# A change to a kernel

A Trainium2 kernel in Tile. Each change is traced through the code before it is run; then its result is given, and at the end why.

## The inputs

From the reference program:

~~~python
D_MODEL = 1024
BATCH = 1
SEQ = 512
DEPTH = 1
GRID_W = 64
CTX_LEN = 256
ATTN_HEADS = 8
ATTN_KV_HEADS = 2
ATTN_HEAD_DIM = 64
ATTN_WINDOW = 128
ATTN_BLOCK = 128
ROPE_BASE = 10000.0
ROPE_PAIRS = ATTN_HEAD_DIM // 4
DN_HEADS = 4
DN_HEAD_DIM = 128
DN_CONV = 5
DN_CHUNK = 64
PEER_HEADS = 8
PEER_KEYS = 128
PEER_EXPERTS = PEER_KEYS * PEER_KEYS
PEER_KEY_DIM = 128
PEER_KEY_HALF = PEER_KEY_DIM // 2
PEER_TOPK = 16
PEER_BLOCK = 128
RMS_EPS = 1e-6
L2_EPS = 1e-6
ATTN_Q = ATTN_HEADS * ATTN_HEAD_DIM
ATTN_KV = ATTN_KV_HEADS * ATTN_HEAD_DIM
DN_WIDTH = DN_HEADS * DN_HEAD_DIM
IN_SPLITS = (ATTN_Q, ATTN_KV, ATTN_KV, 3 * DN_WIDTH, DN_WIDTH, DN_HEADS, DN_HEADS, DN_HEADS, DN_HEADS, 2 * D_MODEL)
IN_COLS = sum(IN_SPLITS)
F32 = jnp.float32
kernel_name = 'hybrid_diffusion_swa_deltanet_peer'
_drawn_inputs = setup_inputs
def setup_inputs(seed: int = 0) -> dict:
    key = jax.random.key(seed)
    ks = jax.random.split(key, 26)
    D = D_MODEL
    L = DEPTH
    nrm = lambda k, shape, scale: jax.random.normal(k, shape, F32) * scale
    def a_log(k):
        return jnp.log(jax.random.uniform(k, (L, DN_HEADS), F32, 1.0, 16.0))
    def dt_bias(k):
        dt = jnp.exp(jax.random.uniform(k, (L, DN_HEADS), F32, math.log(1e-3), math.log(1e-1)))
        return dt + jnp.log(-jnp.expm1(-dt))
    return {
        'x': nrm(ks[0], (BATCH, SEQ, D), 1.0),
        'c': nrm(ks[1], (BATCH, D), 1.0),
        'ctx': nrm(ks[2], (BATCH, CTX_LEN, D), 1.0),
        'c_ctx': nrm(ks[3], (D,), 1.0),
        'w_ada': nrm(ks[4], (L, D, 6 * D), 0.5 * D ** -0.5),
        'b_ada': nrm(ks[5], (L, 6 * D), 0.01),
        'norm_mix': 1.0 + nrm(ks[6], (L, D), 0.01),
        'norm_ffn': 1.0 + nrm(ks[7], (L, D), 0.01),
        'w_in': nrm(ks[8], (L, D, IN_COLS), D ** -0.5),
        'b_gate': nrm(ks[9], (L, 2 * D), 0.01),
        'attn_sink': nrm(ks[10], (L, ATTN_HEADS), 0.5),
        'dn_conv': nrm(ks[11], (L, DN_CONV, 3 * DN_WIDTH), DN_CONV ** -0.5),
        'dn_a_log_f': a_log(ks[12]),
        'dn_dt_bias_f': dt_bias(ks[13]),
        'dn_a_log_b': a_log(ks[14]),
        'dn_dt_bias_b': dt_bias(ks[15]),
        'dn_norm': 1.0 + nrm(ks[16], (L, DN_HEAD_DIM), 0.01),
        'w_br_attn': nrm(ks[17], (L, ATTN_Q, D), ATTN_Q ** -0.5),
        'w_br_dn': nrm(ks[18], (L, DN_WIDTH, D), DN_WIDTH ** -0.5),
        'w_out': nrm(ks[19], (L, D, D), D ** -0.5),
        'peer_wq': nrm(ks[20], (L, D, PEER_HEADS * PEER_KEY_DIM), D ** -0.5),
        'peer_keys': nrm(ks[21], (L, PEER_HEADS, 2, PEER_KEYS, PEER_KEY_HALF), PEER_KEY_HALF ** -0.5),
        'peer_u': nrm(ks[22], (L, PEER_EXPERTS, D), D ** -0.5),
        'peer_v': nrm(ks[23], (L, PEER_EXPERTS, D), PEER_HEADS ** -0.5),
        'final_norm': 1.0 + nrm(ks[24], (D,), 0.01),
    }
def setup_inputs(seed=0):
    import zlib
    import numpy as np
    out = dict(_drawn_inputs(seed))
    spreads = {}
    factors = {'ctx': 3.492,
     'b_ada': 6.116,
     'norm_mix': 8.0,
     'norm_ffn': 64.0,
     'b_gate': 36.795,
     'attn_sink': 8.0,
     'dn_a_log_f': 4.188,
     'dn_dt_bias_f': 2.874,
     'dn_dt_bias_b': 57.973,
     'dn_norm': 39.514,
     'final_norm': 31.562,
     'dn_a_log_b': 8.0}
    for name, (base, spread) in spreads.items():
        noise = np.random.default_rng([zlib.crc32(name.encode()), seed]).standard_normal(out[name].shape)
        drawn = base * np.exp(spread * noise) if base else spread * noise
        out[name] = jnp.asarray(drawn.astype(out[name].dtype))
    for name, factor in factors.items():
        out[name] = (out[name] * factor).astype(out[name].dtype)
    return out
~~~

## The kernel

This version passes the check below. Parts that the changes do not touch are left out, as marked.

~~~python
import math
from contextlib import ExitStack
import numpy as np
import concourse.bass as bass
import concourse.tile as tile
from concourse import mybir
from concourse._compat import with_exitstack
F32 = mybir.dt.float32
F32R = mybir.dt.float32r
BF = mybir.dt.bfloat16
I32 = mybir.dt.int32
U32 = mybir.dt.uint32
# ... lines 13 to 15 left out
PSUM = bass.MemoryType.PSUM
P = 128
D = 1024
KC = D // P
SEQ = 512
CTX = 256
NTB = (SEQ + CTX) // P
NLB = SEQ // P
T = SEQ + CTX
EPS = 1e-6
BIG = 1e30
HEADS = 8
KEYS = 128
TOPK = 16
STAIR = [16, 8, 5, 4, 3, 2, 2, 2]
NCAND = sum(STAIR) + 8
GMIN = -200.0
ATT_STEPS = 3
# ... lines 34 to 39 stand in the diff
LEVELS = [16, 32, 64]
C_BD = 4
C_LV = 5
C_ROT = C_LV + len(LEVELS)
NCONST = C_ROT + 1
BASE = 16
def consts_np():
    i = np.arange(P)
    blocks = [np.eye(P)]
    blocks.append((i[:, None] <= i[None, :]) * 1.0)
    blocks.append((i[:, None] >= i[None, :]) * 1.0)
    blocks.append(np.broadcast_to(i[None, :] * 1.0, (P, P)))
    blocks.append((i[:, None] // BASE == i[None, :] // BASE) * 1.0)
    for s in LEVELS:
        same2 = (i[:, None] // (2 * s)) == (i[None, :] // (2 * s))
        diff = (i[:, None] // s) != (i[None, :] // s)
        blocks.append((same2 & diff) * 1.0)
# ... lines 57 to 61 left out
    blocks.append(rot)
# ... lines 63 to 76 left out
def body(ctx: ExitStack, tc: tile.TileContext, I, out, dbg=lambda *a: None):
    nc = tc.nc
    V, S, G, PE, SP = nc.vector, nc.scalar, nc.gpsimd, nc.tensor, nc.sync
    cp = ctx.enter_context(tc.tile_pool(name="cp", bufs=1))
    def const(shape, name, dt=F32):
        return cp.tile(shape, dt, name=name, tag=name)
    dram = ctx.enter_context(tc.tile_pool(name="dram", bufs=1, space=bass.MemoryType.DRAM))
    wp = ctx.enter_context(tc.tile_pool(name="wp", bufs=1))
    mp = ctx.enter_context(tc.tile_pool(name="mp", bufs=1))
    mq_cm = tc.tile_pool(name="mq", bufs=1)
    mq = mq_cm.__enter__()
    def mqt(shape, name, dt=F32, tag=None):
        return mq.tile(shape, dt, name=name, tag=tag or name)
    mh_cm = tc.tile_pool(name="mh", bufs=1)
    mh = mh_cm.__enter__()
    ods = mp.tile([P, 2, 4, SEQ], F32, name="ods", tag="ods")
    od = ods[:, 0].rearrange("p l (h f) -> p l h f", f=P)
    mid = mp.tile([P, 8, SEQ], F32, name="mid", tag="oT")
    def raw_tile():
        return wp.tile([P, D], F32, name="w_raw", tag="w_raw", bufs=4)
    def split(raw, lo_eng=None, view=lambda a: a):
        hi = wp.tile([P, D], F32R, name="w_hi", tag="w_hi", bufs=3)
        lo = wp.tile([P, D], F32R, name="w_lo", tag="w_lo", bufs=3)
        S.copy(hi, raw)
        (lo_eng or G).tensor_tensor(lo, raw, hi.bitcast(F32), op=ALU.subtract)
        return hi, lo
    def mm3(o, lh, ll, rh, rl, start, stop):
# ... lines 104 to 116 stand in the diff
    r = 0
    vofs = {}
    for nm, src, n in (("c", I["c"][0], 8), ("c_ctx", I["c_ctx"], 8), ("b_ada", I["b_ada"][0], 48),
                       ("norm_mix", I["norm_mix"][0], 8), ("b_gate", I["b_gate"][0], 16), ("dn_norm", I["dn_norm"][0], 1)):
        S.dma_start(vrows[r:r + n], src.rearrange("(n f) -> n f", f=P))
        vofs[nm] = (r, r + n)
        r += n
    nvr = r
    SP.dma_start(cst[:, 0:1], ci[:, 0:1])
    ident = cst[:, C_ID]
    iota = cst[:, C_IOTA]
    xs3 = [mqt([P, 3, D], "x3", tag=t) for t in ("ktm", "vtm")]
    xs = [xs3[i // 3][:, i % 3] for i in range(NTB)]
    wada = []
    def load_wada():
        half, k = divmod(len(wada), KC)
        w = raw_tile()
        SP.dma_start(w, I["w_ada"][0, k * P:(k + 1) * P, half * 1024:(half + 1) * 1024])
        wada.append(w)
    load_wada()
    for tb in range(NTB):
        src = I["ctx"][0, tb * P:(tb + 1) * P] if tb < 2 else I["x"][0, (tb - 2) * P:(tb - 1) * P]
        SP.dma_start(xs[tb], src)
# ... lines 140 to 147 left out
    pt = psum()
# ... lines 149 to 152 left out
    hnorm = const([P, 1], "hnorm")
# ... lines 154 to 157 left out
    scol = const([P, KC, 2], "scol")
    S.activation(scol.rearrange("p k j -> p j k"), vcol[:, 0:16].rearrange("p (j k) -> p j k", j=2), AF.Silu)
    ssum = const([P, NTB], "ssum")
    for tb in range(NTB):
        junk = cv.tile([P, D], F32, name="junk", tag="junk", bufs=1)
        S.activation(junk, xs[tb], AF.Square, accum_out=ssum[:, tb:tb + 1])
    V.tensor_scalar(ssum, ssum, 1.0 / D, EPS, op0=ALU.mult, op1=ALU.add)
    S.activation(ssum, ssum, AF.Sqrt)
    V.reciprocal(ssum, ssum)
    for tb in range(NTB):
        V.tensor_scalar(xs[tb], xs[tb], ssum[:, tb:tb + 1], None, op0=ALU.mult)
    xT = [mqt([P, KC, 256], "xT", tag="qT"), ma.tile([P, KC, 256], F32, name="xT", tag="qTa"),
          ods[:, 1].rearrange("p c f -> p (c f)").rearrange("p (k f) -> p k f", k=KC)]
    n = 0
    for k in range(KC):
        for i in range(3):
            if i % 2 == 0:
                pt = psum()
            o = (i % 2) * 256
            for j in range(2):
                PE.transpose(pt[:, o + j * P:o + (j + 1) * P], xs[2 * i + j][:, k * P:(k + 1) * P], ident)
            (S.copy if n % 2 else V.tensor_copy)(xT[i][:, k], pt[:, o:o + 256])
            n += 1
    acol = const([P, 2, 16], "acol")
    pa_ = psum()
    i = 0
    for half in range(2):
        pts = [psum() for _ in range(2)]
        for k in range(KC):
            if i >= len(wada):
                load_wada()
            w = wada[i]
            i += 1
            for j in range(2):
                PE.matmul(pts[j][:2, :], scol[:, k, :], w[:, j * 512:(j + 1) * 512], start=(k == 0), stop=(k == KC - 1))
        arow = cv.tile([2, D], F32, name="arow", tag="junk", bufs=1)
        for j in range(2):
            V.tensor_copy(arow[:, j * 512:(j + 1) * 512], pts[j][:2, :])
        for n in range(8):
            PE.transpose(pa_[:, 2 * (8 * half + n):2 * (8 * half + n) + 2], arow[:, n * P:(n + 1) * P], ident[:2, :2])
    pv = pa_[:, :32].rearrange("p (n j) -> p j n", j=2)
    b0 = vofs["b_ada"][0]
    for j in range(2):
        V.tensor_tensor(acol[:, j], pv[:, j], vcol[:, b0:b0 + 16], op=ALU.add)
        V.scalar_tensor_tensor(acol[:, j, 8:16], acol[:, j, 8:16], 1.0, vc("norm_mix"), op0=ALU.add, op1=ALU.mult)
    dbg("acol", acol)
    last_load = [None]
    def load_w(cols, src=None):
        src = I["w_in"][0] if src is None else src
        raw = raw_tile()
        rv = raw.rearrange("p (k f) -> p k f", f=P)
        o = 0
        for c0, w in cols:
            last_load[0] = SP.dma_start(rv[:, :, o:o + w], src[:, c0:c0 + w].rearrange("(k p) f -> p k f", p=P))
            o += w
        if o < P:
            hi = wp.tile([P, D], F32R, name="w_hi", tag="w_hi", bufs=3)
            lo = wp.tile([P, D], F32R, name="w_lo", tag="w_lo", bufs=3)
# ... lines 216 to 219 left out
        hi, lo = split(raw)
# ... lines 221 to 233 left out
    for k in range(KC):
        for i in range(3):
            j = 1 if i == 0 else 0
            hi, lo = (a[:, k] for a in hC) if i == 0 else (a[:, k, (i - 1) * 256:i * 256] for a in hL)
# ... lines 238 to 252 left out
    pt = psum()
# ... lines 254 to 256 left out
    def proj_cm(o, w, x, n=P):
        hi, lo = w
        for k in range(KC):
            mm3(o, hi[:, k, :n], lo[:, k, :n], x[0][:, k], x[1][:, k], k == 0, k == KC - 1)
    ktm = mqt([P, 4, NTB, P], "ktm")
    vtm = mqt([P, 4, NTB, P], "vtm")
    qT = mqt([P, 4, SEQ], "qT")
    kTa = ma.tile([P, T], F32, name="kTa", tag="kTa")
    va = ma.tile([P, NTB, P], F32, name="va", tag="va")
    qTa = ma.tile([P, 4, SEQ], F32, name="qTa", tag="qTa")
    gab = const([P, NTB, 16], "gab")
    kss = const([P, 4, NTB], "kss")
    qss = const([P, 4, NLB], "qss")
    gates = dram.tile([20, P, SEQ], F32, name="gates")
    def s5(name):
        return cv.tile([P, SEQ], F32, name=name, tag="s5", bufs=3)
# ... lines 273 to 276 left out
    def silu(o, x):
        n = x.shape[-1]
        t = mid[:, 6:8].rearrange("p a f -> p (a f)")[:, :n]
        S.activation(t, x, AF.Tanh)
        V.scalar_tensor_tensor(o, t, 1.0, x, op0=ALU.add, op1=ALU.mult)
    def to_token_major(tmp, n, dst):
        for tbs in (range(0, 4), range(4, 6)):
            pt = psum()
            for i, tb in enumerate(tbs):
                PE.transpose(pt[:, i * n:(i + 1) * n], tmp[:n, tb * P:(tb + 1) * P], ident[:n, :n])
            V.tensor_copy(dst[:, tbs[0]:tbs[0] + len(tbs)], pt[:, :len(tbs) * n].rearrange("p (t f) -> p t f", f=n))
# ... lines 288 to 297 stand in the diff
            pin = cv.tile([P, T + 8], F32, name="pin", tag="pin", bufs=2)
            G.memset(pin[:, 0:2], 0.0)
            G.memset(pin[:, CTX + 2:CTX + 6], 0.0)
            G.memset(pin[:, T + 6:T + 8], 0.0)
            S.copy(pin[:, CTX + 6:CTX + 6 + SEQ], pl)
            if both:
                S.copy(pin[:, 2:2 + CTX], pc[:, :CTX])
                co = cv.tile([P, T], F32, name="co", tag="co", bufs=2)
                conv(pin, 0, CTX, wcol, co[:, :CTX])
                conv(pin, CTX + 4, SEQ, wcol, co[:, CTX:])
                silu(co, co)
                yield
                dst = ktm if kind == "k" else vtm
                to_token_major(co, P, dst[:, i])
                if kind == "k":
                    for tb in range(NTB):
                        junk = cv.tile([P, P], F32, name="jk", tag="jk", bufs=2)
                        S.activation(junk, ktm[:, i, tb], AF.Square, accum_out=kss[:, i, tb:tb + 1])
            else:
                co = s5("coq")
                conv(pin, CTX + 4, SEQ, wcol, co)
                silu(qT[:, i], co)
# ... lines 320 to 348 left out
    g, beta, Gc, nG, eG, etail, gt, nbe = (ct[n] for n in ("g", "beta", "Gc", "nG", "eG", "etail", "gt", "nbe"))
# ... lines 350 to 357 left out
        V.tensor_scalar(rk, kss, EPS, None, op0=ALU.add)
        S.activation(rk, rk, AF.Sqrt)
        V.reciprocal(rk, rk)
        V.tensor_scalar(rq, qss, EPS, None, op0=ALU.add)
# ... lines 362 to 378 left out
        V.tensor_scalar(z, e, 2.0, None, op0=ALU.add)
        V.reciprocal(z, z)
        V.tensor_tensor(z, z, e, op=ALU.mult)
        V.tensor_tensor(z2, z, z, op=ALU.mult)
# ... lines 383 to 386 left out
        V.tensor_tensor(pol, pol, z, op=ALU.mult)
        V.tensor_scalar(xa, xa, 0.0, None, op0=ALU.max)
        V.scalar_tensor_tensor(xa, pol, 2.0, xa, op0=ALU.mult, op1=ALU.add)
        V.scalar_tensor_tensor(g, xa, -1.0, ealog[:, None, :].to_broadcast(U8), op0=ALU.mult, op1=ALU.mult)
        dbg("g", g)
        V.tensor_scalar(g, g, GMIN, None, op0=ALU.max)
        S.activation(beta, gab[:, :, 8:16], AF.Exp, scale=-1.0)
        V.tensor_scalar(beta, beta, 1.0, None, op0=ALU.add)
# ... lines 395 to 397 left out
        pt = psum()
# ... lines 399 to 410 left out
    oTd = dram.tile([P, 4, SEQ], F32, name="oTd")
# ... lines 412 to 416 left out
    def attention(l):
        po = psum("o")
# ... lines 419 to 425 left out
    def att_group(l, gk, po):
# ... lines 427 to 432 left out
        for c0 in (0, 2):
# ... lines 434 to 436 left out
            pc = psum("s")
# ... lines 438 to 468 left out
            for i in range(len(groups) + 1):
                if i < len(groups):
                    b0, b1 = groups[i]
# ... lines 472 to 478 left out
                if i:
                    b0, b1 = groups[i - 1]
# ... lines 481 to 487 left out
    def step(gens, n=1):
        for x in list(gens[:n]):
            if next(x, "end") == "end":
                gens.remove(x)
    att = [chain(*[attention(l) for l in range(NLB)])]
    pending = []
    for i in range(NP1 + 1):
        wq_.append(load_w(GROUPS[i + AHEAD][2]))
        todo, pending = pending, []
        if i < NP1:
            gen = group(*GROUPS[i][:2], wq_[i])
            next(gen)
            pending.append(gen)
            if GROUPS[i][0] == "v" and GROUPS[i][1] == 0:
                gen = decays()
                next(gen)
                pending.append(gen)
        for gen in todo:
            next(gen, None)
        if i > 6:
            for _ in range(ATT_STEPS):
                step(att)
    while att:
        step(att)
    norms()
    dbg("ktm", ktm); dbg("vtm", vtm); dbg("qT", qT); dbg("gab", gab)
    dbg("kss", kss); dbg("qss", qss)
    ph1.close()
# ... lines 516 to 523 stand in the diff
    slot = {u: i for i, u in enumerate([(0, t) for t in range(6)] + [(1, t) for t in range(6)])}
    def b4(ap, n=4):
        return ap[:, None, :].to_broadcast([P, n, P])
    def v4(pt):
        return pt.rearrange("p (t f) -> p t f", f=P)
    def dt4(name, bufs):
        return dn.tile([P, 4, P], F32, name=name, tag=name, bufs=bufs)
    blk = lambda a: a.rearrange("p (u f) -> p u f", f=P)
    a_slots = [blk(mid[:, i]) for i in range(6)]
    ze_slot, acc_slot = blk(mid[:, 6]), mid[:, 7]
    t_slots = [blk(ods[:, 1, i]) for i in range(4)]
    dm_slot = t_slots.pop()
    ic = const([P, BASE], "ic")
    V.tensor_reduce(ic, ident.rearrange("p (b c) -> p c b", c=BASE), axis=AX.X, op=ALU.add)
    bd = cst[:, C_BD]
    heads = {}
    def col(a, d, t, h):
# ... lines 541 to 568 stand in the diff
                PE.matmul(pD[:, sl], identb, mA[d], start=False, stop=True)
# ... lines 570 to 582 stand in the diff
        n = 6 * BASE
        ad = dram.tile([P, n], F32, name=f"ad{h}")
        SP.dma_start(ad, Ac0.rearrange("p u c -> p (u c)"))
# ... lines 586 to 595 stand in the diff
            for d in range(2):
                us = slice(d * 6, d * 6 + 6)
                j = BASE - 1 - m if d == 0 else m
                ks = slice(j, BASE) if d == 0 else slice(0, j + 1)
                nk = m + 1
                pr = Ac1
                V.tensor_tensor(pr[:, :, :nk], Tc[:, us, ks], rep[:, ks, :, j].rearrange("p k u -> p u k"), op=ALU.mult)
                V.tensor_reduce(Tc[:, us, j], pr[:, :, :nk], axis=AX.X, op=ALU.add)
            if m % 3 == 0:
                yield
        heads[h] = dict(KQ=KQ, A=As, Tc=Tc, unit={}, left=3)
    batched = set()
    def dn_batch(h, bi):
# ... lines 609 to 618 stand in the diff
            s0 = slot[us[i0]]
            V.tensor_tensor(Tt[:, i0:i1].rearrange("p u (b c) -> p u b c", c=BASE),
                            Tc[:, s0:s0 + n, None, :].to_broadcast([P, n, P // BASE, BASE]),
# ... lines 622 to 629 stand in the diff
                PE.matmul(pD2[:, sl], identb, mB[d], start=False, stop=True)
            for i, (d, t) in enumerate(us):
# ... lines 632 to 658 stand in the diff
        for o, f in ((Ze, nbe), (Zb, beta)):
# ... lines 660 to 666 stand in the diff
        for i, u in enumerate(us):
            hd["unit"][u] = (Zb[:, i], WT[:, i], at[:, i] if bi else None)
        hd["left"] -= 1
        batched.add((h, bi))
    scanned = set()
    def dn_scan(h):
        unit = heads[h]["unit"]
        order = [[0, 1, 2, 3, 4, 5], [1, 0, 5, 4, 3, 2]]
        Sx = None
        for step in range(6):
            tt = [order[d][step] for d in range(2)]
# ... lines 678 to 684 stand in the diff
                PE.matmul(pv[:, sl], Zu, vtm[:, h, tt[d]], start=True, stop=(step == 0))
                if step:
                    PE.matmul(pv[:, sl], Wu, Sx[:, d], start=False, stop=True)
            vn, vt = (dn.tile([P, 2, P], F32, name=n, tag=n, bufs=2) for n in ("vn", "vt"))
            if step < 5:
                for d in range(2):
                    S.activation(vt[:, d], pv[:, d * P:(d + 1) * P], AF.Copy, scale=etail[:, tt[d], d * 4 + h:d * 4 + h + 1])
# ... lines 692 to 713 stand in the diff
                for d in range(2):
                    l = tt[d] - 2
                    o = od[:, l, h]
                    if (l, h) not in od_seen:
                        od_seen.add((l, h))
                        V.tensor_scalar(o, po[:, d * 256:d * 256 + P], rqe[:, d, h, l:l + 1], None, op0=ALU.mult)
                    else:
                        V.scalar_tensor_tensor(o, po[:, d * 256:d * 256 + P], rqe[:, d, h, l:l + 1], o, op0=ALU.mult, op1=ALU.add)
                    V.scalar_tensor_tensor(o, po[:, d * 256 + P:d * 256 + 256], rq[:, h, l:l + 1], o, op0=ALU.mult, op1=ALU.add)
            if step < 5:
                Sx = Sn
            if step == 1:
                dbg(f"S{h}", Sn)
            yield
        scanned.add((h, 6))
# ... lines 729 to 735 stand in the diff
            S.activation(e, pl, AF.Tanh, scale=0.5)
            V.scalar_tensor_tensor(e, e, 1.0, pl, op0=ALU.add, op1=ALU.mult)
            S.dma_start(gates[16 + c], e)
        else:
            S.activation(e, pl, AF.Tanh, scale=0.5, bias=hbg[:, c:c + 1])
            S.dma_start(gates[c], e)
    def ada_half(n, half):
        c0 = 2 * D + n * 512
        for k2 in range(2 * half, 2 * half + 2):
            w = raw_tile().rearrange("p (k f) -> p k f", k=2)
            SP.dma_start(w, I["w_ada"][0, k2 * 256:(k2 + 1) * 256, c0:c0 + 512].rearrange("(k p) f -> p k f", p=P))
# ... lines 747 to 760 stand in the diff
    def beside():
        n = 0
        for i in range(NP1, len(GROUPS)):
            if i + AHEAD < len(GROUPS) and len(wq_) <= i + AHEAD:
                wq_.append(load_w(GROUPS[i + AHEAD][2]))
            gate_group(i)
            yield
            if i % 2 and n < 8:
                ada_half(n, 0)
                yield
                ada_half(n, 1)
                yield
                ada_row(n)
                n += 1
        assert n == 8
    front = [chain(*[dn_front(h) for h in range(4)])]
    batches = [(h, bi) for h in range(4) for bi in range(3)]
# ... lines 778 to 810 stand in the diff
    h2g = pp.tile([P, D], F32, name="h2g")
    x2d = dram.tile([NLB, P, D], F32, name="x2d")
    scd = dram.tile([NLB, P, HEADS, 2 * KEYS], F32, name="scd")
    ph3 = ExitStack()
    ps = ph3.enter_context(tc.tile_pool(name="ps3", bufs=1, space=PSUM))
    mg = ph3.enter_context(tc.tile_pool(name="mg", bufs=1))
    def psum(tag="a", name="pt"):
# ... lines 818 to 823 stand in the diff
    SP.dma_start(sh2b, bc(arows[1], P, D))
    SP.dma_start(a2b, bc(arows[2], P, D))
# ... lines 826 to 885 stand in the diff
    r2 = gst([P, NLB], "r2")
    PAIRS = ((3, 2), (0, 1))
    def out_proj(pair):
        xs = {}
        for l in pair:
            xs[l] = gst([P, D], "xr", bufs=2)
            SP.dma_start(xs[l], I["x"][0, l * P:(l + 1) * P])
        acc = {(l, j): psum() for l in pair for j in range(2)}
        for k in range(KC):
            raw = raw_tile()
            SP.dma_start(raw, I["w_out"][0, k * P:(k + 1) * P])
            hi, lo = split(raw)
            for l in pair:
                ls = slice(l * P, (l + 1) * P)
                for j in range(2):
                    js = slice(j * 512, (j + 1) * 512)
                    mm3(acc[l, j], yT_hi[:, k, ls], yT_lo[:, k, ls], hi[:, js], lo[:, js], k == 0, k == KC - 1)
        hs = {}
        for l in pair:
            x = xs[l]
            h = h2g if l == NLB - 1 else gst([P, D], "h2t", bufs=2)
# ... lines 907 to 911 left out
            junk = gst([P, D], "junk")
# ... lines 913 to 920 left out
    def transpose_h2(hs):
        for l, h in hs.items():
            for k0 in (0, 4):
                pt = psum()
                for k in range(4):
                    PE.transpose(pt[:, k * P:(k + 1) * P], h[:, (k0 + k) * P:(k0 + k + 1) * P], ident)
                pv = pt.rearrange("p (k t) -> p k t", k=4)
                hh = h2T_hi[:, k0:k0 + 4, l * P:(l + 1) * P]
                S.copy(hh, pv)
                V.tensor_tensor(h2T_lo[:, k0:k0 + 4, l * P:(l + 1) * P], pv, hh.bitcast(F32), op=ALU.subtract)
    def queries(pair):
        t0 = min(pair) * P
        ts = slice(t0, t0 + 256)
        for h in range(HEADS):
            raw = raw_tile()
            SP.dma_start(raw.rearrange("p (k f) -> p k f", f=P),
                         I["peer_wq"][0, :, h * P:(h + 1) * P].rearrange("(k p) f -> p k f", p=P))
            hi, lo = (a.rearrange("p (k f) -> p k f", f=P) for a in split(raw))
            pt = psum()
            for k in range(KC):
                mm3(pt[:, :256], hi[:, k], lo[:, k], h2T_hi[:, k, ts], h2T_lo[:, k, ts], k == 0, k == KC - 1)
            S.copy(qp[:, h, ts], pt[:, :256])
    def scores(l):
        for h in range(0, HEADS, 2):
            pt = psum()
            for j in range(2):
                PE.matmul(pt[:, j * 256:(j + 1) * 256], qp[:, h + j, l * P:(l + 1) * P], keysT[:, h + j], start=True, stop=True)
            sce = gst([P, 512], "sce", tag="gA", bufs=2)
            S.copy(sce, pt)
            S.dma_start(scd[l, :, h:h + 2].rearrange("p h f -> p (h f)"), sce)
    hs = out_proj(PAIRS[0])
    hs1 = out_proj(PAIRS[1])
    transpose_h2(hs)
    queries(PAIRS[0])
    scores(3)
    transpose_h2(hs1)
    queries(PAIRS[1])
    for l in (2, 0, 1):
        scores(l)
    dbg("x1", x2d)
    ph3.close()
# ... lines 962 to 964 left out
    UT_ = I["peer_u"][0]
    VT_ = I["peer_v"][0]
    NBLK = KEYS
    GRP = 4
    TB = 64
    Gd = dram.tile([DT // TB, KEYS, KEYS, TB], F32, name="Gd")
    Ad = [dram.tile([KEYS, GRP, DT], F32, name=f"Ad{i}") for i in range(NBLK // GRP)]
    gp = ctx.enter_context(tc.tile_pool(name="gp", bufs=1))
# ... lines 973 to 978 left out
    ps = st1.enter_context(tc.tile_pool(name="ps4", bufs=1, space=PSUM))
# ... lines 980 to 982 left out
    def topk(l):
# ... lines 984 to 986 left out
        hi = pkt([P, HEADS, 2, TOPK], "hi", U32)
# ... lines 988 to 1023 left out
        for h in range(HEADS):
            for k in range(TOPK):
                junk = pkt([P, NCAND], "jc", bufs=2)
                V.scalar_tensor_tensor(junk, iota[:, :NCAND], bpf[:, h, k:k + 1], ce[:, h], op0=ALU.is_equal, op1=ALU.mult,
                                       accum_out=ef[:, h, k:k + 1])
# ... lines 1029 to 1035 left out
        V.tensor_reduce(gsum, ge, axis=AX.X, op=ALU.add)
# ... lines 1037 to 1042 left out
        pt = ps.tile([P, 512], F32, name="pm", tag="m", bufs=2)
# ... lines 1044 to 1050 left out
        i1, i2 = pkt([P, P], "i1", bufs=2), pkt([P, P], "i2", bufs=2)
        V.tensor_scalar(ei, eT, 7, None, op0=ALU.arith_shift_right)
# ... lines 1053 to 1058 left out
    def gate_matrices(l):
        while l not in ready:
            yield 0.0
        i1, i2, gT = ready.pop(l)
        prev = None
        for t0 in range(0, P, TB):
# ... lines 1065 to 1085 left out
            pc = (l * P + t0) // TB
            for i0 in range(0, KEYS, 32):
                S.dma_start(Gd[pc, :, i0:i0 + 32], stg[:, i0:i0 + 32])
    def gather_u():
        for j in range(P):
            u = gp.tile([P, D], F32, name="grow", tag="grow", bufs=4)
            G.indirect_dma_start(out=u, out_offset=None, in_=UT_, in_offset=bass.IndirectOffsetOnAxis(ap=exi[:, j:j + 1], axis=0))
            V.tensor_tensor_reduce(out=u, in0=u, in1=h2g, scale=1.0, scalar=0.0, op0=ALU.mult, op1=ALU.add,
                                   accum_out=act[:, j:j + 1])
            yield 1.2
        S.activation(act, act, AF.Gelu_apprx_tanh)
        V.tensor_tensor(act, act, gateg, op=ALU.mult)
# ... lines 1098 to 1119 left out
    def transpose_u(b):
        u = raw_tile()
        SP.dma_start(u, UT_[b * P:(b + 1) * P])
        hi = wp.tile([P, D], F32R, name="w_hi", tag="w_hi", bufs=3)
        lo = wp.tile([P, D], F32R, name="w_lo", tag="w_lo", bufs=3)
# ... lines 1125 to 1138 left out
    for b in range(NBLK):
        if b + 1 < NBLK:
            ut[b + 1] = transpose_u(b + 1)
        hi, lo = ut.pop(b)
# ... lines 1143 to 1161 left out
    ps = st2.enter_context(tc.tile_pool(name="ps5", bufs=1, space=PSUM))
# ... lines 1163 to 1177 left out
        V.tensor_tensor(wl, w, wh.bitcast(F32), op=ALU.subtract)
# ... lines 1179 to 1199 left out
        V.tensor_tensor(o, o, x, op=ALU.add)
        rs = pkt([P, 1], "rs", bufs=2)
        S.activation(x, o, AF.Square, accum_out=rs)
# ... lines 1203 to 1205 left out
        V.scalar_tensor_tensor(o, o, rs, fnb, op0=ALU.mult, op1=ALU.mult)
# ... lines 1207 to 1211 left out
def build(debug=(), stop=None, **inputs):
    import concourse.bacc as bacc
    nc = bacc.Bacc("TRN2", target_bir_lowering=False, num_devices=1)
    arrays, I = {}, {}
    inputs = dict(inputs, consts=consts_np(), rope=rope_np())
    for name in _INS + ["consts", "rope"]:
        a = np.ascontiguousarray(inputs[name])
        arrays[f"in_{name}_dram"] = a
        I[name] = nc.dram_tensor(f"in_{name}_dram", a.shape, mybir.dt.from_np(a.dtype), kind="ExternalInput").ap()
    out = nc.dram_tensor("out_0_dram", (1, SEQ, D), F32, kind="ExternalOutput").ap()
    def dbg(name, ap):
        if name in debug:
            shp = tuple(ap.shape)
            t = nc.dram_tensor("dbg_" + name, shp, ap.dtype, kind="ExternalOutput").ap()
            nc.sync.dma_start(t, ap)
# ... lines 1227 to 1234 left out
~~~

## The check

Each version is built for the chip and then run in the instruction-level simulator with its race detector on. The run must end, and the outputs must be finite and agree with the reference within bounds. A version can fail by a data race, a semaphore race, a deadlock, NaN or inf, wrong values, a read of memory that it has not written, or a refusal by the build. The simulator fills memory that was never written with NaN and refuses most reads of bytes that still belong to an earlier tile. Tile gives a tile its slot at its first write; tiles of one tag take their slots in the order in which the code first writes them, while other ready work may be reordered; a deadlock over slots is found when the kernel is built.

## Change 1, to the kernel above

~~~diff
--- before.py
+++ after.py
@@ -34,6 +34,10 @@
 GATE_EVERY = 2
 FIRST = 2000
 LIVE = 3
+SCAN = 1
+FRONT = 400
+YA = 1
+BANKS = {'f': 1, 'b0': 1, 'b1': 1, 'b2': 1, 's': 2}
 GU, TK, GM, GV = 1.6, 2.2, 1.3, 1.2
 QA, KA, QD, KD, VD, ZD, AB, GATE = 0, 512, 768, 1280, 1792, 2304, 2816, 2832
 C_ID, C_TF, C_TB, C_IOTA = 0, 1, 2, 3
@@ -104,13 +108,17 @@
         PE.matmul(o, lh, rh, start=start, stop=False)
         PE.matmul(o, lh, rl, start=False, stop=False)
         PE.matmul(o, ll, rh, start=False, stop=stop)
+    psg_cm = tc.tile_pool(name="psg", bufs=1, space=PSUM)
+    psg = psg_cm.__enter__()
+    def psum_g():
+        return psg.tile([P, 512], F32, name="pg", tag="g", bufs=2)
     ph1 = ExitStack()
     m1 = ph1.enter_context(tc.tile_pool(name="m1", bufs=1))
     ma = ph1.enter_context(tc.tile_pool(name="ma", bufs=1))
     cv = ph1.enter_context(tc.tile_pool(name="cv", bufs=1))
     ps = ph1.enter_context(tc.tile_pool(name="ps1", bufs=1, space=PSUM))
     def psum(tag="a", name="pt"):
-        return ps.tile([P, 512], F32, name=name, tag=tag, bufs={"a": 4, "s": 3, "o": 1}[tag])
+        return ps.tile([P, 512], F32, name=name, tag=tag, bufs={"a": 2, "s": 3, "o": 1}[tag])
     vrows = cv.tile([96, P], F32, name="vrows")
     cst = const([P, NCONST, P], "cst")
     ci = I["consts"].rearrange("p (n f) -> p n f", f=P)
@@ -288,10 +296,10 @@
     def group(kind, i, w):
         both = kind in ("k", "v", "ka", "va", "ab")
         n = 16 if kind == "ab" else P
-        pl = psum()
+        pl = psum_g()
         proj_cm(pl[:n], w, hL, n)
         if both:
-            pc = psum()
+            pc = psum_g()
             proj_cm(pc[:n, :CTX], w, hC, n)
         if kind in ("k", "v", "q"):
             wcol = {"k": 4, "v": 8, "q": 0}[kind] + i
@@ -516,8 +524,8 @@
     ph2 = ExitStack()
     ps = ph2.enter_context(tc.tile_pool(name="ps2", bufs=1, space=PSUM))
     dn = ph2.enter_context(tc.tile_pool(name="dn", bufs=1))
-    def psum(tag="d", name="pt"):
-        return ps.tile([P, 512], F32, name=name, tag=tag, bufs={"d": 7, "g": 1}[tag])
+    def psum(tag, name="pt"):
+        return ps.tile([P, 512], F32, name=name, tag=tag, bufs=BANKS[tag])
     od_seen = set()
     BATCH = [[(0, 0), (0, 1), (1, 0), (1, 1)], [(0, t) for t in range(2, 6)], [(1, t) for t in range(2, 6)]]
     NU = 12
@@ -541,28 +549,34 @@
         return a[:, t, d * 4 + h:d * 4 + h + 1]
     def dn_front(h):
         kT = dn.tile([P, NTB, P], F32, name="kT", tag="kT", bufs=1)
-        KQ = dn.tile([P, NLB, P], F32, name="KQ", tag="KQ", bufs=2)
         for t0, t1 in ((0, 2), (2, 6)):
-            pt = psum()
+            pt = psum("f")
             for t in range(t0, t1):
                 PE.transpose(pt[:, (t - t0) * P:(t - t0 + 1) * P], ktm[:, h, t], ident)
             S.copy(kT[:, t0:t1], v4(pt[:, :(t1 - t0) * P]))
         yield
         while h >= 2 and heads[h - 2]["left"]:
             yield
-        KK = {}
+        KQ = dn.tile([P, NLB, P], F32, name="KQ", tag="KQ", bufs=2)
+        pt = psum("f")
+        for t in range(NLB):
+            PE.matmul(pt[:, t * P:(t + 1) * P], kT[:, t + 2], qT[:, h, t * P:(t + 1) * P], start=True, stop=True)
+        S.copy(KQ, v4(pt))
+        pts = []
         for t0, t1 in ((0, 2), (2, 6)):
-            pt = psum()
+            pts.append(psum("f"))
             for t in range(t0, t1):
-                KK[t] = pt[:, (t - t0) * P:(t - t0 + 1) * P]
-                PE.matmul(KK[t], kT[:, t], kT[:, t], start=True, stop=True)
+                PE.matmul(pts[-1][:, (t - t0) * P:(t - t0 + 1) * P], kT[:, t], kT[:, t], start=True, stop=True)
+        KK = kT
+        for (t0, t1), pt in zip(((0, 2), (2, 6)), pts):
+            S.copy(KK[:, t0:t1], v4(pt[:, :(t1 - t0) * P]))
         Ac = dn.tile([P, NU, BASE], F32, name="Ac", tag="Ac", bufs=1)
         Tc = dn.tile([P, NU, BASE], F32, name="Tc", tag="Tc", bufs=2)
         As = []
         for bi, us in enumerate(BATCH):
             A, Dm = a_slots[(3 * h + bi) % 6], dm_slot
             As.append(A)
-            pD = psum()
+            pD = psum("f")
             for i, (d, t) in enumerate(us):
                 sl = slice(i * P, (i + 1) * P)
                 PE.matmul(pD[:, sl], col(g, d, t, h).to_broadcast([P, P]), cst[:, C_TF + d], start=True, stop=False)
@@ -570,13 +584,14 @@
             for i, (d, t) in enumerate(us):
                 S.activation(Dm[:, i], pD[:, i * P:(i + 1) * P], AF.Exp, scale=-1.0, bias=col(Gc, d, t, h))
             for i, (d, t) in enumerate(us):
-                V.scalar_tensor_tensor(A[:, i], KK[t], col(beta, d, t, h), Dm[:, i], op0=ALU.mult, op1=ALU.mult)
+                V.scalar_tensor_tensor(A[:, i], KK[:, t], col(beta, d, t, h), Dm[:, i], op0=ALU.mult, op1=ALU.mult)
             G.tensor_tensor(Dm, A, b4(bd), op=ALU.mult)
             parts = [(0, 2), (2, 4)] if bi == 0 else [(0, 4)]
             for i0, i1 in parts:
                 s0 = slot[us[i0]]
                 V.tensor_reduce(Ac[:, s0:s0 + i1 - i0], Dm[:, i0:i1].rearrange("p u (b c) -> p u c b", c=BASE), axis=AX.X, op=ALU.add)
-            yield
+            if YA:
+                yield
         Ac0, Ac1 = Ac[:, :6], Ac[:, 6:]
         V.tensor_tensor(Ac0, Ac0, Ac1, op=ALU.add)
         V.tensor_tensor(Ac0, ic[:, None, :].to_broadcast([P, 6, BASE]), Ac0, op=ALU.subtract)
@@ -586,10 +601,6 @@
         rep = dn.tile([P, BASE, 6, BASE], F32, name="rep", tag="rep", bufs=1)
         SP.dma_start(rep.rearrange("p k u c -> p (k u c)"),
                      bass.AP(tensor=ad.tensor, offset=ad.offset, ap=[[BASE * n, P // BASE], [0, BASE], [1, BASE * n]]))
-        pt = psum()
-        for t in range(NLB):
-            PE.matmul(pt[:, t * P:(t + 1) * P], kT[:, t + 2], qT[:, h, t * P:(t + 1) * P], start=True, stop=True)
-        S.copy(KQ, v4(pt))
         V.tensor_copy(Tc, ic[:, None, :].to_broadcast([P, NU, BASE]))
         yield
         for m in range(1, BASE):
@@ -609,10 +620,10 @@
         us = BATCH[bi]
         hd = heads[h]
         A, Tc = hd["A"][bi], hd["Tc"]
-        while h and ((h - 1, bi) not in batched or (bi == 2 and (h - 1, 6) not in scanned)):
+        while h and ((h - 1, bi) not in batched or (bi and h > 1 and (h - 2, 6) not in scanned)):
             yield
         Tt = t_slots[(3 * h + bi) % 3]
-        Zt = dt4("Zt", 3)
+        Zt = dt4(f"Zt{bi}", 1)
         parts = [(0, 2, 0, 0), (2, 4, 1, 0)] if bi == 0 else [(0, 4, us[0][0], 2)]
         for i0, i1, d, t0 in parts:
             n = i1 - i0
@@ -622,8 +633,8 @@
                             bd.rearrange("p (b c) -> p b c", c=BASE)[:, None].to_broadcast([P, n, P // BASE, BASE]), op=ALU.mult)
         at = None
         if bi:
-            at = dt4("at", 3)
-            pD2 = psum()
+            at = dt4("at", 4)
+            pD2 = psum(f"b{bi}")
             for i, (d, t) in enumerate(us):
                 sl = slice(i * P, (i + 1) * P)
                 PE.matmul(pD2[:, sl], col(g, d, t, h).to_broadcast([P, P]), cst[:, C_TF + d], start=True, stop=False)
@@ -632,27 +643,40 @@
                 S.activation(at[:, i], pD2[:, i * P:(i + 1) * P], AF.Exp, bias=col(nG, d, t, h))
             G.tensor_tensor(at, at, hd["KQ"], op=ALU.mult)
         yield
-        pt = psum()
+        pt = psum(f"b{bi}")
         for i in range(4):
             PE.transpose(pt[:, i * P:(i + 1) * P], Tt[:, i], ident)
         S.copy(Zt, v4(pt))
         NL = len(LEVELS)
-        for l in range(NL):
-            X = dt4("X", 3)
-            px = psum()
-            for i in range(4):
-                PE.matmul(px[:, i * P:(i + 1) * P], A[:, i], Zt[:, i], start=True, stop=True)
-            V.tensor_tensor(X, v4(px), b4(cst[:, C_LV + l]), op=ALU.mult)
+        for l, w in enumerate(LEVELS):
+            def half(a, odd):
+                return a.rearrange("p (b two w) -> p two b w", two=2, w=w)[:, odd]
+            def halves(a, odd):
+                return a.rearrange("p u (b two w) -> p two u b w", two=2, w=w)[:, odd]
+            last = l == NL - 1
+            X = dt4(f"X{bi}", 1)
+            px = psum(f"b{bi}")
+            if last:
+                for i, (d, t) in enumerate(us):
+                    PE.matmul(px[:, i * 64:(i + 1) * 64], A[:, i], half(Zt[:, i], 1 - d), start=True, stop=True)
+                for i0, i1, d, t0 in parts:
+                    V.tensor_tensor(X[:, i0:i1, :64], px[:, i0 * 64:i1 * 64].rearrange("p (u f) -> p u f", f=64),
+                                    half(cst[:, C_LV + l], 1 - d).to_broadcast([P, i1 - i0, 64]), op=ALU.mult)
+            else:
+                for i in range(4):
+                    PE.matmul(px[:, i * P:(i + 1) * P], A[:, i], Zt[:, i], start=True, stop=True)
+                V.tensor_tensor(X, v4(px), b4(cst[:, C_LV + l]), op=ALU.mult)
             yield
-            pz = psum()
-            for i in range(4):
-                PE.matmul(pz[:, i * P:(i + 1) * P], Tt[:, i], X[:, i], start=True, stop=True)
-            V.tensor_tensor(Zt, Zt, v4(pz), op=ALU.subtract)
-            if l < NL - 1:
-                pt = psum()
-                for i in range(4):
-                    PE.matmul(pt[:, i * P:(i + 1) * P], X[:, i], Tt[:, i], start=True, stop=True)
-                V.tensor_tensor(Tt, Tt, v4(pt), op=ALU.subtract)
+            pz = psum(f"b{bi}")
+            for i, (d, t) in enumerate(us):
+                PE.matmul(pz[:, i * 64:(i + 1) * 64], Tt[:, i], X[:, i, :64] if last else half(X[:, i], 1 - d), start=True, stop=True)
+            if not last:
+                for i, (d, t) in enumerate(us):
+                    PE.matmul(pz[:, 256 + i * 64:256 + (i + 1) * 64], X[:, i], half(Tt[:, i], d), start=True, stop=True)
+            for i0, i1, d, t0 in parts:
+                for o, odd, c0 in ((Zt, 1 - d, 0),) + (() if last else ((Tt, d, 256),)):
+                    ov = halves(o[:, i0:i1], odd)
+                    V.tensor_tensor(ov, ov, pz[:, c0 + i0 * 64:c0 + i1 * 64].rearrange("p (u b w) -> p u b w", u=i1 - i0, w=w), op=ALU.subtract)
         while len(batched) < 3 * h + bi or (h and bi and (h - 1, 2 if bi == 1 else 6) not in scanned):
             yield
         Zb, Ze, WT = dt4("Zb", 4), ze_slot, dt4("WT", 4)
@@ -660,7 +684,7 @@
             for i0, i1, d, t0 in parts:
                 n = i1 - i0
                 V.tensor_tensor(o[:, i0:i1], Zt[:, i0:i1], f[:, t0:t0 + n, d * 4 + h:d * 4 + h + 1].to_broadcast([P, n, P]), op=ALU.mult)
-        pt = psum()
+        pt = psum(f"b{bi}")
         for i, (d, t) in enumerate(us):
             PE.matmul(pt[:, i * P:(i + 1) * P], ktm[:, h, t], Ze[:, i], start=True, stop=True)
         S.copy(WT, v4(pt))
@@ -678,7 +702,7 @@
             scanned.add((h, step))
             while any((d, tt[d]) not in unit for d in range(2)):
                 yield
-            pv = psum()
+            pv = psum("s")
             for d in range(2):
                 Zu, Wu, _ = unit[d, tt[d]]
                 sl = slice(d * P, (d + 1) * P)
@@ -692,22 +716,21 @@
             if step >= 2:
                 V.tensor_copy(vn, pv[:, :256].rearrange("p (d f) -> p d f", d=2))
             if step >= 2:
-                po = psum()
+                po = psum("s")
                 for d in range(2):
                     l = tt[d] - 2
                     PE.matmul(po[:, d * 256:d * 256 + P], qT[:, h, l * P:(l + 1) * P], Sx[:, d], start=True, stop=True)
             yield
             if step < 5:
-                pS = psum()
                 Sn = dn.tile([P, 2, P], F32, name="Sx", tag="Sx", bufs=3)
                 for d in range(2):
-                    PE.matmul(pS[:, d * P:(d + 1) * P], ktm[:, h, tt[d]], vt[:, d], start=True, stop=True)
+                    PE.matmul(pv[:, 256 + d * P:256 + (d + 1) * P], ktm[:, h, tt[d]], vt[:, d], start=True, stop=True)
                 if step == 0:
-                    V.tensor_copy(Sn, pS[:, :256].rearrange("p (d f) -> p d f", d=2))
+                    V.tensor_copy(Sn, pv[:, 256:].rearrange("p (d f) -> p d f", d=2))
                 else:
                     for d in range(2):
                         V.scalar_tensor_tensor(Sn[:, d], Sx[:, d], gt[:, tt[d], d * 4 + h:d * 4 + h + 1],
-                                               pS[:, d * P:(d + 1) * P], op0=ALU.mult, op1=ALU.add)
+                                               pv[:, 256 + d * P:256 + (d + 1) * P], op0=ALU.mult, op1=ALU.add)
             if step >= 2:
                 for d in range(2):
                     PE.matmul(po[:, d * 256 + P:d * 256 + 256], unit[d, tt[d]][2], vn[:, d], start=True, stop=True)
@@ -729,7 +752,7 @@
     arows = dram.tile([4, D], F32, name="arows")
     def gate_group(i):
         kind, c, cols = GROUPS[i]
-        pl = psum("g")
+        pl = psum_g()
         proj_cm(pl, wq_[i], hL)
         e = dn.tile([P, SEQ], F32, name="ge", tag="ge", bufs=2)
         if kind == "z":
@@ -747,14 +770,14 @@
             for kk in range(2):
                 k = 2 * k2 + kk
                 if k == 0:
-                    V.tensor_scalar(acc_slot, w[:, kk], scol[:, k, 0:1], None, op0=ALU.mult)
+                    G.tensor_scalar(acc_slot, w[:, kk], scol[:, k, 0:1], None, op0=ALU.mult)
                 else:
-                    V.scalar_tensor_tensor(acc_slot, w[:, kk], scol[:, k, 0:1], acc_slot, op0=ALU.mult, op1=ALU.add)
+                    G.scalar_tensor_tensor(acc_slot, w[:, kk], scol[:, k, 0:1], acc_slot, op0=ALU.mult, op1=ALU.add)
     def ada_row(n):
         c0 = 2 * D + n * 512
         br = raw_tile()[:1, :512]
         SP.dma_start(br, I["b_ada"][0:1, c0:c0 + 512])
-        pt = psum("g")
+        pt = psum_g()
         PE.matmul(pt[:1, :], ones[:, :1], acc_slot, start=True, stop=True)
         V.tensor_tensor(br, pt[:1, :], br, op=ALU.add)
         SP.dma_start(arows[n // 2:n // 2 + 1, (n % 2) * 512:(n % 2 + 1) * 512], br)
@@ -778,33 +801,27 @@
     live, scans, nscan = [], [], 0
     side = [beside()]
     tick = 0
-    oss = dn.tile([P, NLB, 4], F32, name="oss")
+    oss = const([P, NLB, 4], "oss")
     while front or live or batches or scans or nscan < 4:
         with tc.high_priority(offset=FIRST):
-            step(front)
+            with tc.high_priority(offset=FRONT):
+                step(front)
             while len(live) < LIVE and batches and batches[0][0] in heads:
                 live.append(dn_batch(*batches.pop(0)))
             step(live, LIVE)
             if nscan < 4 and nscan in heads and (0, 0) in heads[nscan]["unit"]:
                 scans.append(dn_scan(nscan))
                 nscan += 1
-            step(scans, 4)
+            for _ in range(SCAN):
+                step(scans, 4)
         tick += 1
         if tick % GATE_EVERY == 0:
             step(side)
     print("ticks", tick, "left", len(side))
-    for l in range(NLB):
-        for h in range(4):
-            junk = dn.tile([P, 2, P], F32, name="vn", tag="vn", bufs=2)[:, 0]
-            S.activation(junk, od[:, l, h], AF.Square, accum_out=oss[:, l, h:h + 1])
-    dbg("od", od)
-    V.tensor_scalar(oss, oss, 1.0 / P, EPS, op0=ALU.mult, op1=ALU.add)
-    S.activation(oss, oss, AF.Sqrt)
-    V.reciprocal(oss, oss)
-    V.tensor_tensor(od, od, oss[:, :, :, None].to_broadcast([P, NLB, 4, P]), op=ALU.mult)
     while side:
         step(side)
     ph2.close()
+    psg_cm.__exit__(None, None, None)
     mh_cm.__exit__(None, None, None)
     mq_cm.__exit__(None, None, None)
     pp = ctx.enter_context(tc.tile_pool(name="pp", bufs=1))
@@ -818,6 +835,80 @@
         return ps.tile([P, 512], F32, name=name, tag="a", bufs=8)
     def gst(shape, name, dt=F32, bufs=1, tag=None):
         return mg.tile(shape, dt, name=name, tag=tag or name, bufs=bufs)
+    yT_hi = gst([P, KC, SEQ], "yT_hi", F32R)
+    yT_lo = gst([P, KC, SEQ], "yT_lo", F32R)
+    oT = gst([P, 2, 4, SEQ], "oT", F32R)
+    oT_hi, oT_lo = oT[:, 0], oT[:, 1]
+    ysum = mp.tile([P, KC, SEQ], F32, name="ysum", tag="oT")
+    def gate_tile(i):
+        t = gst([P, SEQ], "gA", bufs=3)
+        SP.dma_start(t, gates[i])
+        return t
+    for c in range(0, 4, 2):
+        raw = raw_tile().rearrange("p (c f) -> p c f", c=2)
+        SP.dma_start(raw, oTd[:, c:c + 2])
+        S.copy(oT_hi[:, c:c + 2], raw)
+        V.tensor_tensor(oT_lo[:, c:c + 2], raw, oT_hi[:, c:c + 2].bitcast(F32), op=ALU.subtract)
+    for m0 in range(0, KC, 2):
+        raw = raw_tile()
+        rv = raw.rearrange("p (c f) -> p c f", c=4)
+        for gk in range(2):
+            SP.dma_start(rv[gk * 64:(gk + 1) * 64],
+                         I["w_br_attn"][0, gk * 256:(gk + 1) * 256, m0 * P:(m0 + 2) * P].rearrange("(c p) f -> p c f", p=64))
+        hi, lo = (a.rearrange("p (c f) -> p c f", c=4) for a in split(raw))
+        for m in (m0, m0 + 1):
+            fs = slice((m - m0) * P, (m - m0 + 1) * P)
+            gA = gate_tile(m)
+            pA = psum()
+            for c in range(4):
+                mm3(pA, hi[:, c, fs], lo[:, c, fs], oT_hi[:, c], oT_lo[:, c], c == 0, c == 3)
+            V.scalar_tensor_tensor(ysum[:, m], gA, 1.0, pA, op0=ALU.add, op1=ALU.mult)
+    for l in range(NLB):
+        for h in range(4):
+            junk = gst([P, P], "junkn", bufs=2)
+            S.activation(junk, od[:, l, h], AF.Square, accum_out=oss[:, l, h:h + 1])
+    dbg("od", od)
+    V.tensor_scalar(oss, oss, 1.0 / P, EPS, op0=ALU.mult, op1=ALU.add)
+    S.activation(oss, oss, AF.Sqrt)
+    V.reciprocal(oss, oss)
+    V.tensor_tensor(od, od, oss[:, :, :, None].to_broadcast([P, NLB, 4, P]), op=ALU.mult)
+    dT = gst([P, 2, 4, SEQ], "dT", F32R)
+    dT_hi, dT_lo = dT[:, 0], dT[:, 1]
+    for h in range(4):
+        szh = gate_tile(16 + h)
+        pt = psum()
+        for l in range(NLB):
+            PE.transpose(pt[:, l * P:(l + 1) * P], od[:, l, h], ident)
+        V.scalar_tensor_tensor(szh, pt, hnorm, szh, op0=ALU.mult, op1=ALU.mult)
+        S.copy(dT_hi[:, h], szh)
+        V.tensor_tensor(dT_lo[:, h], szh, dT_hi[:, h].bitcast(F32), op=ALU.subtract)
+    dbg("dT", dT_hi.bitcast(F32))
+    keysT = gst([P, HEADS, 2 * KEYS], "keysT")
+    kr = raw_tile().rearrange("k (h f) -> k h f", h=HEADS)
+    for p in range(2):
+        SP.dma_start(kr[:, :, p * 64:(p + 1) * 64], I["peer_keys"][0, :, p].rearrange("h k d -> k h d"))
+    G.memset(keysT, 0.0)
+    for h0 in range(0, HEADS, 4):
+        pt = psum()
+        for h in range(4):
+            PE.transpose(pt[:, h * P:(h + 1) * P], kr[:, h0 + h], ident)
+        pv = pt.rearrange("p (h f) -> p h f", h=4)
+        V.tensor_copy(keysT[0:64, h0:h0 + 4, 0:KEYS], pv[0:64])
+        V.tensor_copy(keysT[64:P, h0:h0 + 4, KEYS:], pv[64:P])
+    for m0 in range(0, KC, 2):
+        raw = raw_tile()
+        SP.dma_start(raw.rearrange("p (c f) -> p c f", c=4), I["w_br_dn"][0, :, m0 * P:(m0 + 2) * P].rearrange("(c p) f -> p c f", p=P))
+        hi, lo = (a.rearrange("p (c f) -> p c f", c=4) for a in split(raw))
+        for m in (m0, m0 + 1):
+            fs = slice((m - m0) * P, (m - m0 + 1) * P)
+            gD = gate_tile(8 + m)
+            pB = psum()
+            for c in range(4):
+                mm3(pB, hi[:, c, fs], lo[:, c, fs], dT_hi[:, c], dT_lo[:, c], c == 0, c == 3)
+            V.scalar_tensor_tensor(gD, gD, 1.0, pB, op0=ALU.add, op1=ALU.mult)
+            V.tensor_tensor(gD, gD, ysum[:, m], op=ALU.add)
+            S.copy(yT_hi[:, m], gD)
+            V.tensor_tensor(yT_lo[:, m], gD, yT_hi[:, m].bitcast(F32), op=ALU.subtract)
     gt1b, a2b, sh2b = (gst([P, D], n) for n in ("gt1b", "a2b", "sh2b"))
     nfb = gst([P, D], "nfb", tag="junk")
     SP.dma_start(gt1b, bc(arows[0], P, D))
@@ -826,60 +917,6 @@
     V.tensor_scalar(gt1b, gt1b, 0.5, None, op0=ALU.mult)
     SP.dma_start(nfb, bc(I["norm_ffn"][0], P, D))
     V.scalar_tensor_tensor(a2b, a2b, 1.0, nfb, op0=ALU.add, op1=ALU.mult)
-    keysT = gst([P, HEADS, 2 * KEYS], "keysT")
-    G.memset(keysT, 0.0)
-    for h in range(HEADS):
-        kr = gst([P, 2, 64], "kr", bufs=2)
-        SP.dma_start(kr, I["peer_keys"][0, h].rearrange("p k d -> k p d"))
-        pt = psum()
-        PE.transpose(pt[:, :P], kr.rearrange("k p d -> k (p d)"), ident)
-        V.tensor_copy(keysT[0:64, h, 0:KEYS], pt[0:64, :P])
-        V.tensor_copy(keysT[64:P, h, KEYS:], pt[64:P, :P])
-    szh = []
-    for h in range(4):
-        szh.append(gst([P, SEQ], "sz", tag="gA" if h % 2 else "gD", bufs=2))
-        SP.dma_start(szh[h], gates[16 + h])
-    oT = gst([P, 2, 4, SEQ], "oT", F32R)
-    oT_hi, oT_lo = oT[:, 0], oT[:, 1]
-    for c in range(4):
-        SP.dma_start(mid[:, c], oTd[:, c])
-        S.copy(oT_hi[:, c], mid[:, c])
-        V.tensor_tensor(oT_lo[:, c], mid[:, c], oT_hi[:, c].bitcast(F32), op=ALU.subtract)
-    dT = gst([P, 2, 4, SEQ], "dT", F32R)
-    dT_hi, dT_lo = dT[:, 0], dT[:, 1]
-    for h in range(4):
-        pt = psum()
-        for l in range(NLB):
-            PE.transpose(pt[:, l * P:(l + 1) * P], od[:, l, h], ident)
-        f = gst([P, SEQ], "df", bufs=1)
-        V.scalar_tensor_tensor(f, pt, hnorm, szh[h], op0=ALU.mult, op1=ALU.mult)
-        S.copy(dT_hi[:, h], f)
-        V.tensor_tensor(dT_lo[:, h], f, dT_hi[:, h].bitcast(F32), op=ALU.subtract)
-    dbg("dT", dT_hi.bitcast(F32))
-    yT_hi = gst([P, KC, SEQ], "yT_hi", F32R)
-    yT_lo = gst([P, KC, SEQ], "yT_lo", F32R)
-    for m in range(KC):
-        ms = slice(m * P, (m + 1) * P)
-        raw = raw_tile()
-        rv = raw.rearrange("p (k f) -> p k f", f=P)
-        for gk in range(2):
-            SP.dma_start(rv[gk * 64:(gk + 1) * 64, 0:4],
-                         I["w_br_attn"][0, gk * 256:(gk + 1) * 256, ms].rearrange("(c p) f -> p c f", p=64))
-        SP.dma_start(rv[:, 4:8], I["w_br_dn"][0, :, ms].rearrange("(c p) f -> p c f", p=P))
-        hi, lo = (a.rearrange("p (k f) -> p k f", f=P) for a in split(raw))
-        gA, gD = gst([P, SEQ], "gA", bufs=2), gst([P, SEQ], "gD", bufs=2)
-        SP.dma_start(gA, gates[m])
-        SP.dma_start(gD, gates[8 + m])
-        pA, pB = psum(), psum()
-        for c in range(4):
-            mm3(pA, hi[:, c], lo[:, c], oT_hi[:, c], oT_lo[:, c], c == 0, c == 3)
-        for c in range(4):
-            mm3(pB, hi[:, 4 + c], lo[:, 4 + c], dT_hi[:, c], dT_lo[:, c], c == 0, c == 3)
-        V.scalar_tensor_tensor(gA, gA, 1.0, pA, op0=ALU.add, op1=ALU.mult)
-        V.scalar_tensor_tensor(gD, gD, 1.0, pB, op0=ALU.add, op1=ALU.mult)
-        V.tensor_tensor(gA, gA, gD, op=ALU.add)
-        S.copy(yT_hi[:, m], gA)
-        V.tensor_tensor(yT_lo[:, m], gA, yT_hi[:, m].bitcast(F32), op=ALU.subtract)
     qp = mg.tile([P, HEADS, SEQ], F32, name="qp", tag="dT")
     h2T_hi = mp.tile([P, KC, SEQ], F32R, name="h2T_hi", tag="oT")
     h2T_lo = mp.tile([P, KC, SEQ], F32R, name="h2T_lo", tag="ods")
~~~

### Trace

1. Hunks in order.
 - Constants `SCAN`, `FRONT`, `YA`, `BANKS` are added.
 - PSUM pool `psg` (tag "g", 2 bufs) is added, and `ps1` tag "a" goes from 4 bufs to 2.
 - `group` takes `pl` and `pc` from `psum_g`.
 - `ps2` becomes f1, b0 1, b1 1, b2 1, s2.
 - `dn_front` moves the KQ product earlier and copies KK into `kT`.
 - `dn_batch` uses per-batch tags `Zt{bi}` and `X{bi}`, half-width products, and a new wait condition.
 - `dn_scan` puts the state product into `pv[:, 256:]`.
 - The gate and ada rows use `psum_g`, and the `acc_slot` sums move to GpSimd.
 - `oss` becomes a constant tile, and the od normalisation moves to phase 3.
 - `psg_cm` is closed after `ph2`.
 - Phase 3 builds ysum, dT, keysT and yT in a new order.

2. PSUM totals. Phase 1: g2 + a2 + s3 + o1 = 8 banks. Phase 2: g2 + (1+1+1+1+2) = 8. Phase 3: 8 of tag "a", after `psg_cm.__exit__`. The Trainium skill's PSUM page gives 8 banks per partition, so all three phases fit exactly.

3. Does every user of tag "a" in phase 1 live with two banks? The x transposes hold one `pt` at a time, each holding up to two 256-column blocks and then copied out. They rotate over two banks without trouble.

4. The w_ada section holds more: `pa_ = psum()`, then in each half `pts = [psum() for _ in range(2)]`. That is three tiles of tag "a". `pa_` takes no slot at the call, so its first write must be found. It is `PE.transpose(pa_[:, 2 * (8 * half + n):...], arow[...], ...)`, inside the half loop and after the matmuls of half 0. First writes of the tag therefore run: half 0 pts[0], half 0 pts[1], pa_, half 1 pts[0], half 1 pts[1].

5. Half 0 by hand. pts[0] takes bank A and pts[1] bank B at k=0, once earlier `pt` tiles are read. For k=0..7, w0..w7 pass through `raw_tile` (tag `w_raw`, bufs=4), and each w is freed once its j=0 and j=1 matmuls are done. w4 can take w0's slot after k=0, and so on through w7. Then `V.tensor_copy(arow[...], pts[j][:2, :])` reads both banks and both are freed. `pa_` takes one, say A, and columns 0..15 are written. Half 0 completes.

6. When is `pa_` released? Its last accesses are the reads through `pv = pa_[:, :32]...` in `V.tensor_tensor(acol[:, j], pv[:, j], ...)`, after the half loop. The half 1 transposes also write columns 16..31 of it. So bank A stays with `pa_` throughout half 1.

7. Half 1 by hand. At k=0, pts[0] takes bank B. The first matmul into pts[1] needs a third bank, and the tag has two. It must wait for `pa_` or for half 1 pts[0].
 - `pa_` cannot go: its release needs the half 1 transposes, which read `arow`. The part of `arow` holding columns 512..1023 is copied from pts[1]. This path is a cycle in itself.
 - pts[0] goes only after its `V.tensor_copy`, which needs all its matmuls, k=0..7.

8. Could reordering let pts[0] finish its eight matmuls alone, then hand bank B to pts[1]? The j=0 matmuls for k=0..3 need w8, w9, w10 and w11, which fill the four `w_raw` slots. k=4 needs w12. w12's DMA needs a slot, so w8 (or another of the four) must be released. Each is also read by the j=1 matmul, `PE.matmul(pts[j][:2, :], scol[:, k, :], w[:, j * 512:(j + 1) * 512], ...)`, into pts[1], which has no bank. So w12 waits for pts[1], pts[1] waits for pts[0], and pts[0] waits for w12. The cycle is closed.

9. Might left-out lines widen a slot count? Lines 140 to 147 may hold further `load_wada()` calls, but those only load earlier in the same tag. `load_wada` gets its tile from `raw_tile`, printed with `bufs=4`, and the tag "a" count is printed as 2. At the old count of 4, `pa_` and two pts made three, which fits; the change alone takes the third bank away. No data prefetched earlier can hold eight half 1 tiles in four slots.

10. The other places, briefly. `dn_front` has `pts.append(psum("f"))` twice on one bank. Does the second wait for ever? The first is freed by `S.copy(KK[:, 0:2], ...)`, which overwrites only kT blocks 0 and 1, while the second product reads blocks 2..5. The copy, though later in the code, depends on nothing from the second tile, so ready work frees the bank. KQ reads `kT[:, t + 2]` before blocks 2..5 are overwritten, and that dependency is on bytes Tile tracks.

11. `dn_scan`: the state matmuls with start=True clear bits over the whole bank of `pv`. The groups in columns 0..255 have already ended with stop=True and none adds later, and clearing leaves data intact, so the vn copy still reads good values. In `po`, the second write falls on disjoint columns after the earlier group has closed.

12. The GpSimd sums read `w`, `scol` and `acc_slot`, all in SBUF, so the rule that GpSimd cannot touch PSUM is kept. At the last level, `half(...)` of a 128-wide block gives one run of 64. `X[:, i0:i1, :64]` is written before `X[:, i, :64]` is read, and the last-level product reads nothing beyond column 63.

13. `group` for kinds with `both` holds two "g" banks. `S.copy(pin[...], pl)` and the `pc` copy free them, and neither waits on a later group in the printed lines.

14. Phase 3: `oss` is a constant-pool tile, so it outlives `dn`. `gates` rows are written by `gate_group` before `while side` ends. `keysT` gets `G.memset` before its copies. `ysum` takes tag "oT" after `mid`. No earlier fault shows there.

15. Weighing. Steps 4 to 8 give a slot cycle that every schedule meets: three tiles of tag "a" in two banks, with the four-slot weight ring removing the only escape. It lies in the opening part of the kernel, before anything in phases 2 or 3. The forecast is that slot assignment finds a deadlock while the kernel is built.

Verdict before the run: it deadlocks (chance of passing: 4 in 100).

### Result

The version was refused by the build.

~~~text
ValueError: I-2730: Engine Pool is invalid for TensorScalarPtr instruction. Must be DVE. A scalar_tensor_tensor runs only on the Vector engine (DVE), and the compiler refuses the program. Use nc.vector.scalar_tensor_tensor
  line 819, in body: step(side)
  line 498, in step: if next(x, "end") == "end":
  line 792, in beside: ada_half(n, 0)
  line 775, in ada_half: G.scalar_tensor_tensor(acc_slot, w[:, kk], scol[:, k, 0:1], acc_slot, op0=ALU.mult, op1=ALU.add)
~~~

## Trying a fix

The message refuses `G.scalar_tensor_tensor(acc_slot, w[:, kk], ...)`, line 775 in `ada_half`: that instruction exists only on the Vector engine, and change 1 moved it from `V` to `G`. The `k == 0` call, `G.tensor_scalar` with the same scalar column, was traced before it and was accepted. A repair that keeps the sums on GpSimd must form the product and the running sum with operations that GpSimd has. Scaling `w[:, kk]` in place by `G.tensor_scalar`, then adding with `G.tensor_tensor`, keeps the sums off the Vector engine. The refusal came while `body` was still being traced, so slots were not yet assigned. The cycle of steps 4 to 8 therefore still stands: `pa_` and two `pts` need three banks of tag "a", which has 2. Tag "o" has one bank that no printed line uses before `attention`, so `pa_` goes there.

~~~diff
--- before.py
+++ after.py
@@ -188,5 +188,5 @@
             n += 1
     acol = const([P, 2, 16], "acol")
-    pa_ = psum()
+    pa_ = psum("o")
     i = 0
     for half in range(2):
@@ -773,5 +773,6 @@
                     G.tensor_scalar(acc_slot, w[:, kk], scol[:, k, 0:1], None, op0=ALU.mult)
                 else:
-                    G.scalar_tensor_tensor(acc_slot, w[:, kk], scol[:, k, 0:1], acc_slot, op0=ALU.mult, op1=ALU.add)
+                    G.tensor_scalar(w[:, kk], w[:, kk], scol[:, k, 0:1], None, op0=ALU.mult)
+                    G.tensor_tensor(acc_slot, acc_slot, w[:, kk], op=ALU.add)
     def ada_row(n):
         c0 = 2 * D + n * 512
~~~

Both GpSimd operations have forms already accepted in this kernel, and all operands lie in SBUF; Tile orders the in-place product before the add. `pa_` leaves tag "a" to the two `pts`, and its bank is free again after the `acol` adds, well before `attention`. No pool grows through the patch. What remains is risk that the refusal hid: SBUF totals in phase 3, `sce` asking 2 buffers of tag "gA" beside 3, and left-out users of tag "a". Passing is more likely than not. Chance of passing: 72 in 100.

The patched version was refused by the build.

~~~text
AssertionError: In a pool, same tags must have the same bufs, align_bytes and offset, but bufs 2 != 3 or align_bytes 32 != 32 or offset None != None for gA
  line 1266, in build: body(tc, I, out, dbg)
  line 993, in body: scores(3)
  line 986, in scores: sce = gst([P, 512], "sce", tag="gA", bufs=2)
  line 838, in gst: return mg.tile(shape, dt, name=name, tag=tag or name, bufs=bufs)
~~~

### A second try, on top of the first

The run shows that the first fault is gone: `ada_half` is traced to its end, and another fault that the refusal hid now shows. Whether the move of `pa_` suffices is not yet known, since the build stops before slots are assigned. The message says that one tag of a pool must keep one count: bufs 2 against 3 for gA; alignment and offset agree. Change 1 lets `gate_tile` create "gA" in pool `mg` with `bufs=3`, and `scores`, first called as `scores(3)`, still asks for `tag="gA", bufs=2` through `gst`. While `sce` and the gate tiles share the tag, the repair must make the counts equal. Raising `sce` to 3 adds no memory, as the tag already owns three buffers, while lowering `gate_tile` would undo part of the change. The other printed tags that `mg` shares, "junk" and "dT", agree at 1.

~~~diff
--- before.py
+++ after.py
@@ -984,5 +984,5 @@
             for j in range(2):
                 PE.matmul(pt[:, j * 256:(j + 1) * 256], qp[:, h + j, l * P:(l + 1) * P], keysT[:, h + j], start=True, stop=True)
-            sce = gst([P, 512], "sce", tag="gA", bufs=2)
+            sce = gst([P, 512], "sce", tag="gA", bufs=3)
             S.copy(sce, pt)
             S.dma_start(scd[l, :, h:h + 2].rearrange("p h f -> p (h f)"), sce)
~~~

`sce` and the gate tiles have the same shape and now the same count, so the assertion holds and `mg` does not grow. The third buffer only lets one more score tile wait for its store. `out_proj` and `queries` already passed the tracing in this run. Slot assignment, SBUF totals with the three-buffer gate tag, and the values of the half-width products have yet to be checked; they carry most of the remaining risk. Chance of passing: 77 in 100.

The patched version passed the check.

The passing run shows that the three edits suffice together. Neither earlier run reached slot assignment, so the slot cycle was never run and the move of `pa_` is not proven alone. The patch cures the faults; on a chip it was not run. It gives up the fused operation, and `w[:, kk]` is overwritten. The tag's count could also be made equal at 2 in `gate_tile`; `pa_` could also come from `psum_g()`. Neither of these was run.

## Why change 1 failed

The rule that decides the first refusal comes from the message: a `scalar_tensor_tensor` runs only on the Vector engine. The passing kernel issued these sums on `V`, which protected them.

The second refusal has its own rule, stated by the assertion: all tiles of one tag in a pool must be requested with the same count. Before the change, `sce` and the gate tiles both asked for two buffers of "gA", so the shared tag was consistent.

On a chip. The build refuses this version, so no program exists and nothing reaches a chip.

The trace in hindsight. Step 12 went wrong. It took up the GpSimd sums and settled them by memory alone: operands "all in SBUF, so the rule that GpSimd cannot touch PSUM is kept". Whether Pool has the instruction `G.scalar_tensor_tensor` was assumed. The printed code gave a warning: in the lines shown, every other `scalar_tensor_tensor` is on `V`, while `G` outside `ada_half` carries `memset`, `tensor_tensor` and DMA. That pattern raises the question; the message states the rule.

Step 14 passed over the tag "gA". It checked the new tiles of phase 3 and not the unchanged line in `scores` that shares their tag with another count.

The count in steps 4 to 8 stands: `pa_` and two `pts` make three tiles for two banks, and four `w_raw` slots cannot hold eight half 1 tiles. The patched version lacks that fault, since `pa_` moved to tag "o". The ranking in step 15 failed: it went by place in the kernel, but Tile schedules only when the TileContext exits, and both refusals were raised before that, while the body was traced.

To carry over. When a change moves an instruction to another engine, check that the engine has that instruction as well as access to the operands' memory. When it gives a tag a new count, check every tile that shares the tag, in unchanged lines too. A refusal raised while the body is traced comes before a slot deadlock, which is found only at scheduling.
